# A change to a kernel

A Trainium2 kernel in raw Bass. Each change is traced through the code before it is run; then its result is given, and at the end why.

## The inputs

From the reference program:

~~~python
D_MODEL = 1024
BATCH = 1
SEQ = 1024
DEPTH = 1
HEAD_DIM = 64
N_Q_HEADS = 8
N_KV_HEADS = 2
ATTN_WIDTH = N_Q_HEADS * HEAD_DIM
KV_WIDTH = N_KV_HEADS * HEAD_DIM
CONV_WIDTH = D_MODEL - ATTN_WIDTH
MIX_WIDTH = ATTN_WIDTH + CONV_WIDTH
CONV_KERNEL = 31
WINDOW = 128
BLOCK = 128
ROPE_THETA = 10000.0
EPS = 1e-6
IN_WIDTH = ATTN_WIDTH + 2 * KV_WIDTH + ATTN_WIDTH + 2 * CONV_WIDTH + CONV_WIDTH
kernel_name = "hybrid_swa_sink_conformer_adaln"
_drawn_inputs = setup_inputs
def setup_inputs(seed: int = 0) -> dict:
    key = jax.random.key(seed)
    ks = jax.random.split(key, 16)
    f32 = jnp.float32
    n = lambda k, shape, s: jax.random.normal(k, shape, f32) * s
    return {
        "x": n(ks[0], (BATCH, SEQ, D_MODEL), 1.0),
        "c": n(ks[1], (BATCH, D_MODEL), 1.0),
        "w_ada": n(ks[2], (DEPTH, D_MODEL, 3 * D_MODEL), 0.5 * D_MODEL ** -0.5),
        "b_ada": n(ks[3], (DEPTH, 3 * D_MODEL), 0.02),
        "norm_w": 1.0 + n(ks[4], (DEPTH, D_MODEL), 0.02),
        "w_in": n(ks[5], (DEPTH, D_MODEL, IN_WIDTH), D_MODEL ** -0.5),
        "q_norm_w": 1.0 + n(ks[6], (DEPTH, HEAD_DIM), 0.02),
        "k_norm_w": 1.0 + n(ks[7], (DEPTH, HEAD_DIM), 0.02),
        "sinks": n(ks[8], (DEPTH, N_Q_HEADS), 0.5),
        "conv_w": n(ks[9], (DEPTH, CONV_KERNEL, CONV_WIDTH), CONV_KERNEL ** -0.5),
        "conv_b": n(ks[10], (DEPTH, CONV_WIDTH), 0.02),
        "ln_w": 1.0 + n(ks[11], (DEPTH, CONV_WIDTH), 0.02),
        "ln_b": n(ks[12], (DEPTH, CONV_WIDTH), 0.02),
        "w_out": n(ks[13], (DEPTH, MIX_WIDTH, D_MODEL), MIX_WIDTH ** -0.5),
    }
def setup_inputs(seed=0):
    import zlib
    import numpy as np
    out = dict(_drawn_inputs(seed))
    spreads = {}
    factors = {'b_ada': 7.04,
     'norm_w': 8.0,
     'q_norm_w': 8.0,
     'k_norm_w': 8.0,
     'sinks': 64.0,
     'conv_b': 26.486,
     'ln_w': 39.335,
     'ln_b': 40.595}
    for name, (base, spread) in spreads.items():
        noise = np.random.default_rng([zlib.crc32(name.encode()), seed]).standard_normal(out[name].shape)
        drawn = base * np.exp(spread * noise) if base else spread * noise
        out[name] = __import__('jax').numpy.asarray(drawn.astype(out[name].dtype))
    for name, factor in factors.items():
        out[name] = (out[name] * factor).astype(out[name].dtype)
    return out
~~~

## The kernel

This version passes the check below. Parts that the changes do not touch are left out, as marked.

~~~python
from contextlib import ExitStack
import numpy as np
import concourse.bass as bass
from concourse import mybir
F32 = mybir.dt.float32
F32R = mybir.dt.float32r
U8 = mybir.dt.uint8
ALU = mybir.AluOpType
ACT = mybir.ActivationFunctionType
AX = mybir.AxisListType
P = 128
D = 1024
S = 1024
HALF = 512
KT = D // P
NT = S // P
# ... lines 17 to 20 left out
TAPS = 31
PAD = TAPS - 1
ZW = S + 32
NCT = 4
EPS = 1e-6
FILL = -1.0e38
U = 256
Q0, K0, GA0, A0, G0, GB0 = 0, 512, 768, 1280, 1792, 2304
def build(nc, x, c, w_ada, b_ada, norm_w, w_in, q_norm_w, k_norm_w, sinks,
# ... lines 30 to 34 left out
    Z_AT = W_AT
# ... lines 36 to 43 left out
    lnA = at("lnA", [S], F32, Z_AT)
    lnB = at("lnB", [S], F32, Z_AT + 4096)
    vrows = at("vrows", [P], F32, Z_AT)
    cwrows = at("cwrows", [512], F32, Z_AT + 512)
# ... lines 48 to 79 left out
    ident = small("ident", [P])
    ones = small("ones", [P])
# ... lines 82 to 90 left out
    tiny = small("tiny", [12])
    ssx = small("ssx", [NT])
# ... lines 93 to 107 left out
    with ExitStack() as ctx:
        def psum(name, shape):
            return ctx.enter_context(nc.psum_tensor(name, [P] + shape, F32))
        def sem(name):
            return ctx.enter_context(nc.semaphore(name))
        pm = psum("pm", [3, HALF])
        ps = psum("ps", [2, HALF])
        tr = psum("tr", [2, HALF])
        pv = psum("pv", [HALF])
        s_vec, s_cw, s_bc, s_first = sem("s_vec"), sem("s_cw"), sem("s_bc"), sem("s_first")
        s_x = [sem(f"s_x{t}") for t in range(NT)]
        s_slab = [sem(f"s_slab{i}") for i in range(3)]
        s_raw = [sem(f"s_raw{i}") for i in range(3)]
        s_rope = sem("s_rope")
        s_xr = [sem(f"s_xr{t}") for t in range(NT)]
        s_out = sem("s_out")
        g_const, g_rsx, g_tab = sem("g_const"), sem("g_rsx"), sem("g_tab")
# ... lines 125 to 135 stand in the diff
        a_link = sem("a_link")
        g_add = [sem(f"g_add{i}") for i in range(18)]
        a_neg = sem("a_neg")
        d_cact, d_xn, d_ada, a_ab, d_hlo = sem("d_cact"), sem("d_xn"), sem("d_ada"), sem("a_ab"), sem("d_hlo")
# ... lines 140 to 147 stand in the diff
                 (w_out, U), (w_out, 0), (w_out, 2 * U), (w_out, 3 * U)]
        slots = [1, 2, 3, 1, 2, 3, 1, 2, 3, 1, 2, 3, 1, 0, 2]
        used = [10, 9, 12, 16, 31, 31, 32, 36, 40, 44, 48]
# ... lines 151 to 174 left out
        def wait_split(engine, u, p=1):
            i = pieces.index((u, p))
            if i in LATER:
                engine.wait_ge(d_wlo, LATER.index(i) + 1)
                return
            for q in range(p + 1):
                engine.wait_ge(g_add[ADDED.index(pieces.index((u, q)))], 16 * transfers(u, q))
# ... lines 182 to 209 left out
        conv_order = []
# ... lines 211 to 220 left out
        def conv_done(i, what, a=0):
            return conv_order.index((i, what, a)) + 1
# ... lines 223 to 226 left out
        conv_out = [cacc[:, 0, :], cacc[:, 1, :], z[:, 0, 0:S], z[:, 1, 0:S]]
# ... lines 228 to 234 left out
        def conv_half(i, half):
            return conv_out[i].rearrange("p (b m) -> p b m", b=2)[:, :, half * (HALF // 2):(half + 1) * (HALF // 2)]
        def swish_buffer(i, what):
            first = 0 if what == "tanh" else HALF
            return sq[1 + 2 * (i % 2)][:, first:first + HALF].rearrange("p (b m) -> p b m", b=2)
        sq = [lnbuf[:, 0, 0:S], lnbuf[:, 1, 0:S], lnA[:, :], lnB[:, :]]
# ... lines 241 to 246 stand in the diff
                    was, n = raws[r - 3]
                    if was == "g":
                        sp.wait_ge(d_gp, n + 1)
                    elif n in LATER:
                        sp.wait_ge(d_wlo, LATER.index(n) + 1)
                    else:
                        sp.wait_ge(a_neg, ADDED.index(n) + 1)
                dst = raw[:, r % 3, :]
                if kind == "g":
                    sp.dma_start(dst, w_ada[0, i * P:(i + 1) * P, 2 * D:3 * D]).then_inc(s_raw[r % 3], 16)
                    return
                u, p = pieces[i]
                for to, src in piece_source(u, p, dst.rearrange("p (k n) -> p k n", k=4)):
                    sp.dma_start(to, src).then_inc(s_raw[r % 3], 16)
            def load_slab(k, parts=(0, 1)):
                if k >= 3:
                    sp.wait_ge(p_ada, k - 2)
                for part in parts:
                    sp.dma_start(slab[:, k % 3, :, part, :],
                                 w_ada[0, :, part * D + k * P:part * D + (k + 1) * P].rearrange("(t p) n -> p t n", p=P)
# ... lines 267 to 274 stand in the diff
            load_raw(1)
            load_slab(3)
            load_slab(4)
            load_raw(2)
            load_slab(5)
# ... lines 280 to 284 left out
            for t in range(4, NT):
                sp.dma_start(xs[:, t, :], x[0, t * P:(t + 1) * P, :]).then_inc(s_x[t], 16)
            sp.dma_start(wqk[:, 0, :], q_norm_w.to_broadcast([P, DH])).then_inc(s_bc, 16)
            sp.dma_start(wqk[:, 1, :], k_norm_w.to_broadcast([P, DH])).then_inc(s_bc, 16)
            sp.dma_start(snk[:, :], sinks.to_broadcast([P, NH])).then_inc(s_bc, 16)
            def load_rope(t):
                if t:
                    sp.wait_ge(g_tab, t)
                sp.dma_start(ropr[:, :], rope_rows[t * P:(t + 1) * P, :]).then_inc(s_rope, 16)
# ... lines 294 to 310 left out
            for i in range(2 * NT + 1):
                sp.wait_ge(d_fin, i + 1)
                t, sl = i % NT, slice(i // NT * HALF, (i // NT + 1) * HALF)
                if i >= 2 * NT - 1:
                    t, sl = NT - 1, slice(HALF + (i - 2 * NT + 1) * U, HALF + (i - 2 * NT + 2) * U)
# ... lines 316 to 318 left out
        def _(gp):
            linked = [0]
            def link(ins):
                linked[0] += 1
                ins.then_inc(g_link, 1)
                gp.wait_ge(g_link, linked[0])
# ... lines 325 to 336 left out
            def w_lo(i):
                u, p = pieces[i]
                gp.wait_ge(a_neg, ADDED.index(i) + 1)
                for to, src in piece_source(u, p, whalf(i, 1)):
                    gp.dma_start(to, src, accum_op=ALU.add).then_inc(g_add[ADDED.index(i)], 16)
# ... lines 342 to 379 left out
            for n in range(12):
# ... lines 381 to 391 left out
                if b2 == 0:
                    gp.wait_ge(a_sel, 2)
# ... lines 394 to 399 left out
            w_lo(22)
            w_lo(23)
            def y_lo(i):
                k, half = y_order[i]
                gp.wait_ge(a_yhi, i + 1)
# ... lines 405 to 414 stand in the diff
            for i in range(26, 30):
                w_lo(i)
        @block.tensor
        def _(pe):
            pe.wait_ge(g_const, 4)
            pe.wait_ge(s_vec, 96)
            pe.transpose(pv[:, 0:52], vrows[0:52, :], ident[0:52, 0:52]).then_inc(p_rows, 1)
            def x_transposes(idx):
                half, k = idx // KT, idx % KT
                if k == 0:
                    pe.wait_ge(d_xn, 4 * half + 4)
                if idx >= 2:
                    pe.wait_ge(a_h32, idx - 1)
                for t in range(4):
                    last = pe.transpose(tr[:, k % 2, t * P:(t + 1) * P], xs[:, 4 * half + t, k * P:(k + 1) * P], ident[:, :])
                last.then_inc(p_xT, 1)
            def ada_bank(k):
                return pv if k % 2 == 0 else ps[:, 1, :]
# ... lines 433 to 442 stand in the diff
                    if (k, part) == (0, 0):
                        pe.wait_ge(s_first, 16)
# ... lines 445 to 457 left out
                return pe.matmul(out, hi_w, lo_x, start=False, stop=last)
            def channel_step(out, slot, col, half, k):
# ... lines 460 to 471 stand in the diff
            early = [(pm[:, 0, :], 1, 0), (pm[:, 1, :], 1, P), (pm[:, 2, :], 0, 0), (ps[:, 0, :], 0, P)]
            for k in range(KT):
                if k + 1 < KT:
                    x_transposes(k + 1)
# ... lines 476 to 478 left out
                if k % 2 == 0:
                    pe.wait_ge(d_wlo, k // 2 + 1)
                for e, (bank, slot, col) in enumerate(early):
                    last = channel_step(bank, slot, col, 0, k)
# ... lines 483 to 488 stand in the diff
                if k == 1:
                    keep_busy(ps[:, 1, 256:512], 2)
            def channel_tile(i, out, slot, col, half, each=None):
                for k in range(KT):
                    if each:
                        each(k)
                    if i == 6:
                        pe.wait_ge(d_hlo, KT + k + 1)
                    last = channel_step(out, slot, col, half, k)
                last.then_inc(p_main, 1)
# ... lines 499 to 507 stand in the diff
            channel_tile(8, pm[:, 2, :], 1, P, 1)
            pe.wait_ge(d_glu, 2)
            channel_tile(9, ps[:, 0, :], 0, P, 1)
            def bank(i):
                return pm[:, (i - 10) % 3, :]
# ... lines 513 to 608 left out
            for t in range(NT):
                ts = slice(t * P, (t + 1) * P)
                for part in range(2):
                    i = 16 + 2 * t + part
                    for k in range(KT):
# ... lines 614 to 618 left out
                        if part == 0:
                            o = bank(i).rearrange("p (s n) -> p s n", s=2)
                            w_hi, w_lo = wts[:, 2:4, 0, k, :], wts[:, 2:4, 1, k, :]
                        else:
                            o = bank(i)[:, 0:256]
                            w_hi, w_lo = wts[:, 1, 0, k, :], wts[:, 1, 1, k, :]
# ... lines 625 to 629 left out
            def gate_row():
                pe.wait_ge(d_gdiag, 1)
                pe.wait_ge(a_pt, 2 * NT)
                for half in range(2):
# ... lines 634 to 661 stand in the diff
                for half in range(2):
                    last = pe.matmul(ps[:, half, :], ones[:, :], lnbuf[:, 0, half * HALF:(half + 1) * HALF],
                                     start=True, stop=True)
                last.then_inc(p_bc, 1)
            for m in range(2 * NCT):
                n = NT + m
                for half in range(2):
                    i = 32 + 2 * m + half
                    for k in range(KT):
# ... lines 671 to 683 stand in the diff
                        if half == 0 and m % 2 == 0 and k % 4 == 0:
                            wait_split(pe, 7 + m // 2, k // 4)
                        last = channel_step(bank(i), (1 + m // 2) % 3, (m % 2) * P, half, k)
                    last.then_inc(p_main, 1)
            obanks = [tr[:, 0, :], tr[:, 1, :], pm[:, 2, :], pm[:, 0, :], pm[:, 1, :]]
# ... lines 689 to 702 left out
                pe.matmul(o, h[:, 0, k, ts], w[1], start=False, stop=False)
                return pe.matmul(o, h[:, 1, k, ts], w[0], start=False, stop=(k == KT - 1))
# ... lines 705 to 711 stand in the diff
                    pe.wait_ge(d_gate, 14 + i - 2)
                for k in range(NCT):
# ... lines 714 to 719 stand in the diff
                if i == NT:
                    wait_split(pe, 13)
# ... lines 722 to 726 left out
                last.then_inc(p_out, 1)
            for part in range(2):
                pe.wait_ge(d_o, 2 * NT - 5 + part)
                for k in range(KT):
                    last = out_half(k, part)
                last.then_inc(p_out, 1)
        @block.scalar
        def _(act):
            linked = [0]
            def link(ins):
# ... lines 737 to 746 stand in the diff
            act.wait_ge(a_cols, 1)
            act.activation(cact[:, :], cols[:, C_C:C_C + KT], ACT.Tanh, scale=0.5).then_inc(a_cols, 1)
            def sum_x(t):
                act.wait_ge(s_x[t], 16)
                if t:
                    act.wait_ge(a_ssx, t)
                act.activation(junk[:, :], xs[:, t, :], ACT.Square, accum_out=ssx[:, t:t + 1]).then_inc(a_ssx, 1)
            def w_hi(i):
                u, _ = pieces[i]
                r = raw_at["w", i]
                act.wait_ge(s_raw[r % 3], raw_due[r])
                if free[u]:
                    act.wait_ge(p_main, free[u])
                src = raw_half(i)
                act.activation(whalf(i, 0), src, ACT.Copy).then_inc(a_hi, 1)
                if i in ADDED:
                    act.activation(whalf(i, 1), src, ACT.Copy, scale=-1.0).then_inc(a_neg, 1)
            def factors(k):
                act.wait_ge(p_ada, k + 1)
                b = pv if k % 2 == 0 else ps[:, 1, :]
                act.activation(modA[:, k:k + 1], b[:, 1:2], ACT.Identity, scale=cols[:, C_NW + k:C_NW + k + 1],
                               bias=bs1[:, k:k + 1]).then_inc(a_ab, 1)
                act.activation(modB[:, k:k + 1], b[:, 0:1], ACT.Identity,
                               bias=cols[:, C_SH + k:C_SH + k + 1]).then_inc(a_ab, 1)
            def modulate(idx):
                k = idx % KT
                if 0 < idx < KT:
                    factors(k)
                act.wait_ge(p_xT, idx + 1)
                act.wait_ge(a_ab, 2 * k + 2)
                if idx >= 2:
                    act.wait_ge(d_hlo, idx - 1)
                half = idx // KT
                for dst in (h32[:, idx % 2, :], h[:, 0, k, half * HALF:(half + 1) * HALF]):
                    last = act.activation(dst, tr[:, idx % 2, :], ACT.Identity, scale=modA[:, k:k + 1],
# ... lines 782 to 795 stand in the diff
                    w_hi((k + 1) // 2)
            w_hi(4)
            w_hi(5)
            for t in range(4, NT):
                sum_x(t)
# ... lines 801 to 872 left out
            def tanh_gate(m, half):
                i = 32 + 2 * m + half
                act.wait_ge(p_main, i + 1)
                if m < NCT:
                    if m == 0:
                        act.wait_ge(d_gcol, 1)
                    if m == 2:
                        act.wait_ge(p_PV, NT)
                    if m == 3:
                        act.wait_ge(p_PT, 16)
                    dst = gb[:, m, half * HALF:(half + 1) * HALF]
                else:
                    if m > NCT:
                        act.wait_ge(d_ya, 2 * (m - NCT - 1) + half + 1)
                    dst = obuf[:, half, :]
                act.activation(dst, bank(i), ACT.Tanh, scale=0.5).then_inc(a_tanh, 1)
            for n in range(16):
                t, b2, b3, b4 = n - 1, n - 2, n - 3, n - 4
# ... lines 891 to 897 stand in the diff
                if 0 <= b3 < NT:
                    exps(b3, 0)
# ... lines 900 to 909 left out
                if n == 11:
                    tanh_gate(2, 0)
                    tanh_gate(2, 1)
                if 0 <= b3 < NT:
# ... lines 914 to 925 stand in the diff
                    w_hi(2 * n)
                    w_hi(2 * n + 1)
                if 8 <= n < 15 and n != 10:
                    tanh_gate(n - 8, 0)
                if n == 10:
                    w_hi(20)
                    w_hi(21)
                if n == 12:
# ... lines 934 to 944 stand in the diff
            def y_hi(k, half):
                sl = slice(half * HALF, (half + 1) * HALF)
                if k < NCT:
                    act.wait_ge(d_ya, 2 * k + half + 1)
                else:
                    act.wait_ge(d_yb, half * NCT + k - NCT + 1)
                act.wait_ge(p_main, 47 + half)
                act.activation(h[:, 0, k, sl], y_src(k, sl), ACT.Copy).then_inc(a_yhi, 1)
            def swish(i):
                half, ct = i // NCT, i % NCT
                act.wait_ge(d_e, i + 1)
                if i >= 2:
                    act.wait_ge(d_yb, i - 1)
                act.activation(swish_buffer(i, "tanh"), conv_half(ct, half), ACT.Tanh, scale=lnc[:, 0, ct:ct + 1],
                               bias=lnc[:, 1, ct:ct + 1])
                act.activation(swish_buffer(i, "value"), conv_half(ct, half), ACT.Identity, scale=lnc[:, 2, ct:ct + 1],
# ... lines 961 to 971 stand in the diff
                y_hi(k, 1)
            for k in range(NCT, KT):
                y_hi(k, 0)
                if k < KT - 1:
                    swish(k + 1)
# ... lines 977 to 981 left out
        def _(dve):
            linked = [0]
            def link(ins):
                linked[0] += 1
                ins.then_inc(d_link, 1)
                dve.wait_ge(d_link, linked[0])
            dve.wait_ge(a_cols, 2)
# ... lines 989 to 996 left out
            def normalize_x(t):
                dve.wait_ge(g_rsx, t + 1)
                dve.tensor_scalar(xs[:, t, :], xs[:, t, :], rsx[:, t:t + 1], None, ALU.mult).then_inc(d_xn, 1)
            def ada_sums(k, part=None):
# ... lines 1001 to 1009 left out
                for ct in range(7):
# ... lines 1011 to 1014 left out
                    else:
                        dve.wait_ge(d_ada, first + ct - 2)
                        ins = dve.scalar_tensor_tensor(out=acc, in0=src, scalar=cact[:, ct:ct + 1], in1=acc,
# ... lines 1018 to 1020 left out
                dve.tensor_tensor(ada_acc[:, k % 2, 0, cs], ada_acc[:, k % 2, 0, cs], ada_acc[:, k % 2, 1, cs],
                                  ALU.add).then_inc(d_ada, 1)
            def split_h(idx):
                half, k = idx // KT, idx % KT
                sl = slice(half * HALF, (half + 1) * HALF)
                dve.wait_ge(a_h32, idx + 1)
                dve.tensor_tensor(h[:, 1, k, sl], h32[:, idx % 2, :], h[:, 0, k, sl].bitcast(F32),
                                  ALU.subtract).then_inc(d_hlo, 1)
            def weights_lo(i):
# ... lines 1030 to 1038 stand in the diff
            ada_sums(1)
            ada_sums(2)
            for k in range(1, KT):
# ... lines 1042 to 1050 left out
            def gate_sum(i):
                r = raw_at["g", i]
                dve.wait_ge(s_raw[r % 3], raw_due[r])
                if i == 0:
                    dve.wait_ge(p_ada, KT)
                    ins = dve.tensor_scalar(gacc[:, :], raw[:, r % 3, :], cact[:, i:i + 1], None, ALU.mult)
                else:
                    dve.wait_ge(d_gp, i)
                    ins = dve.scalar_tensor_tensor(out=gacc[:, :], in0=raw[:, r % 3, :], scalar=cact[:, i:i + 1],
                                                   in1=gacc[:, :], op0=ALU.mult, op1=ALU.add)
                ins.then_inc(d_gp, 1)
            gate_sum(0)
            gate_sum(1)
# ... lines 1064 to 1071 stand in the diff
                dve.wait_ge(p_main, use + 1)
                dve.wait_ge(a_tanh, n_tanh)
                dve.scalar_tensor_tensor(out=z_parted(i, half), in0=z_parted(i, half), scalar=1.0, in1=parted(src),
                                         op0=ALU.add, op1=ALU.mult).then_inc(d_glu, 1)
            done = [0]
            def conv(n):
                for i, what, a in conv_order[done[0]:done[0] + n]:
                    even, odd = conv_out[i][:, 0:HALF], conv_out[i][:, HALF:S]
                    tmp, bias = conv_tmp[i], cols[:, C_CB + i:C_CB + i + 1]
                    if what == "even taps":
                        src, weight = z[:, i, a:a + HALF], cw[:, i, 2 * a:2 * a + 1]
                        if a == 0:
                            dve.wait_ge(d_link, pads)
                            dve.wait_ge(d_glu, (3, 4, 6, 8)[i])
                            if i:
                                dve.wait_ge(d_conv, conv_done(i - 1, "even tokens"))
                            ins = dve.tensor_scalar(even, src, weight, None, ALU.mult)
                        else:
                            dve.wait_ge(d_conv, conv_done(i, what, a - 1))
                            ins = dve.scalar_tensor_tensor(out=even, in0=src, scalar=weight, in1=even, op0=ALU.mult, op1=ALU.add)
                    elif what == "odd taps":
# ... lines 1093 to 1095 left out
                        else:
                            dve.wait_ge(d_conv, conv_done(i, what, a - 1))
                            ins = dve.scalar_tensor_tensor(out=tmp, in0=src, scalar=weight, in1=tmp, op0=ALU.mult, op1=ALU.add)
                    elif what == "both":
                        dve.wait_ge(d_conv, conv_done(i, "even taps", 15))
                        ins = dve.scalar_tensor_tensor(out=odd, in0=even, scalar=bias, in1=tmp[:, 1:HALF + 1],
                                                       op0=ALU.subtract, op1=ALU.add)
                    elif what == "even tokens":
                        dve.wait_ge(d_conv, conv_done(i, "both"))
                        ins = dve.scalar_tensor_tensor(out=even, in0=even, scalar=bias, in1=tmp[:, 0:HALF], op0=ALU.add, op1=ALU.add)
                    elif what == "fold":
                        ins = dve.tensor_tensor(z[:, i, 0:zw - 1], z[:, i, 0:zw - 1], z[:, i, zw:ZW - 1], ALU.add)
                    else:
                        src, weight = z[:, i, a:a + HALF], cws[:, i, a:a + 1] if a else cw[:, i, 0:1]
                        dve.wait_ge(d_conv, conv_done(i, what, a - 1) if a else conv_done(i, "fold"))
                        ins = dve.scalar_tensor_tensor(out=odd, in0=src, scalar=weight, in1=odd, op0=ALU.mult,
                                                       op1=ALU.add if a else ALU.subtract)
                    ins.then_inc(d_conv, 1)
                done[0] += n
            dve.wait_ge(a_cols, 3)
            dve.tensor_tensor(cws[:, :, 1:16], cw[:, :, 2:TAPS:2], cw[:, :, 1:TAPS:2], ALU.add).then_inc(d_link, 1)
            linked[0] += 1
            pads = linked[0]
# ... lines 1119 to 1130 stand in the diff
            conv(7)
            glu(3, 0, pm[:, 1, :], 14, 4)
            conv(7)
            glu(3, 1, pm[:, 2, :], 15, 8)
            dve.wait_ge(p_gcol, 1)
            dve.tensor_tensor(gcol[:, :], tr[:, 0, 0:KT], cols[:, C_GT:C_GT + KT], ALU.add).then_inc(d_gcol, 1)
            def bank(i):
                return pm[:, (i - 10) % 3, :]
            def sum_squares(t):
# ... lines 1140 to 1142 left out
                dve.tensor_reduce(ssq[:, :], rot2[:, :].rearrange("p (h d) -> p h d", d=DH), AX.X, ALU.add).then_inc(d_ss, 1)
# ... lines 1144 to 1177 left out
            def row_max(b):
# ... lines 1179 to 1190 left out
                dve.tensor_tensor(sdiff[:, :].rearrange("p (jj g jh) -> p jj g jh", jj=2, g=NKV), m,
                                  snk[:, :].rearrange("p (g jj jh) -> p jj g jh", g=NKV, jj=2), ALU.add).then_inc(d_nmx, 1)
# ... lines 1193 to 1198 left out
            def gate(m, half):
                i = 32 + 2 * m + half
                sl = slice(half * HALF, (half + 1) * HALF)
                dve.wait_ge(a_tanh, 8 + 2 * m + half + 1)
                dst = gb[:, m, sl] if m < NCT else obuf[:, half, :]
                dve.scalar_tensor_tensor(out=dst, in0=dst, scalar=1.0, in1=bank(i), op0=ALU.add,
                                         op1=ALU.mult).then_inc(d_gate, 1)
                if m >= NCT:
                    j = m - NCT
# ... lines 1208 to 1227 stand in the diff
            def scale_diagonal():
                dve.wait_ge(g_rstd, 1)
                dve.tensor_tensor(lnbuf[:, 0, 0:S].rearrange("p (t n) -> p t n", t=NT),
                                  ident[:, :].unsqueeze(1).to_broadcast([P, NT, P]),
                                  rsx[:, :].unsqueeze(2).to_broadcast([P, NT, P]), ALU.mult).then_inc(d_ldiag, 1)
            for n in range(16):
                t, b2, b3 = n - 1, n - 2, n - 3
                if n == 0:
# ... lines 1236 to 1238 left out
                    conv(5)
                if n == 11:
# ... lines 1241 to 1252 stand in the diff
                    conv(2)
                    rope_sums(t)
                    conv(1)
                    rope_scale(t)
                if n == 9:
                    conv(9)
                if n == 10:
                    dve.wait_ge(g_mask, 2 * NT - 2)
# ... lines 1261 to 1272 stand in the diff
                    if n == 7:
# ... lines 1274 to 1280 stand in the diff
                        weights_lo(15)
                    row_max(b2)
                if n == 1:
# ... lines 1284 to 1301 stand in the diff
                dve.tensor_tensor(e, e, ps[:, :, half * (HALF // 2):(half + 1) * (HALF // 2)], ALU.mult).then_inc(d_e, 1)
            def swish(i):
                half, ct = i // NCT, i % NCT
                ty = swish_buffer(i, "tanh")
                dve.wait_ge(a_ty, i + 1)
                link(dve.scalar_tensor_tensor(out=ty, in0=ty, scalar=1.0, in1=swish_buffer(i, "value"), op0=ALU.add,
                                              op1=ALU.mult))
                y = gb[:, ct, half * HALF:(half + 1) * HALF].rearrange("p (m b) -> p b m", b=2)
                dve.tensor_tensor(y, y, ty, ALU.mult).then_inc(d_yb, 1)
            def y_lo(k, half):
                dve.wait_ge(a_yhi, y_order.index((k, half)) + 1)
                sl = slice(half * HALF, (half + 1) * HALF)
                dve.tensor_tensor(h[:, 1, k, sl], y_src(k, sl), h[:, 0, k, sl].bitcast(F32), ALU.subtract).then_inc(d_ylo, 1)
            dve.wait_ge(p_bc, 1)
# ... lines 1316 to 1332 stand in the diff
                if k < KT - 1:
                    swish(k + 1)
# ... lines 1335 to 1337 left out
            for i in range(2 * NT + 1):
# ... lines 1339 to 1342 left out
                sl = slice(n * HALF + first, n * HALF + first + width)
                o = obuf[:, i % 2, first:first + width]
                dve.wait_ge(p_out, i + 1)
                dve.tensor_tensor(o, obanks[i % 5][:, first:first + width], gbc[:, sl], ALU.mult).then_inc(d_o, 1)
                dve.wait_ge(s_xr[t], 16)
                dve.wait_ge(d_o, i + 1)
                dve.tensor_tensor(xr[:, t, sl], xr[:, t, sl], o, ALU.add).then_inc(d_fin, 1)
# ... lines 1350 to 1366 left out
~~~

## The check

Each version is built for the chip and then run in the instruction-level simulator with its race detector on. The run must end, and the outputs must be finite and agree with the reference within bounds. A version can fail by a data race, a semaphore race, a deadlock, NaN or inf, wrong values, a read of memory that it has not written, or a refusal by the build. The simulator fills memory that was never written with NaN and refuses most reads of bytes that still belong to an earlier tile.

## Change 1, to the kernel above

~~~diff
--- before.py
+++ after.py
@@ -125,11 +125,11 @@
         g_rs, g_mask = sem("g_rs"), sem("g_mask")
         g_blk0, g_ylo, g_link = sem("g_blk0"), sem("g_ylo"), sem("g_link")
         d_ylo, d_fin = sem("d_ylo"), sem("d_fin")
-        d_s01, g_rstd, d_gp = sem("d_s01"), sem("g_rstd"), sem("d_gp")
+        d_sum, g_rstd, d_gp = sem("d_sum"), sem("g_rstd"), sem("d_gp")
         p_rows, p_xT, p_ada, p_main = sem("p_rows"), sem("p_xT"), sem("p_ada"), sem("p_main")
         p_gcol, p_gbc, p_T, p_S, p_PT, p_PV = sem("p_gcol"), sem("p_gbc"), sem("p_T"), sem("p_S"), sem("p_PT"), sem("p_PV")
-        p_mean, p_sq, p_var, p_bc, p_out = sem("p_mean"), sem("p_sq"), sem("p_var"), sem("p_bc"), sem("p_out")
-        a_lv, d_wlo = sem("a_lv"), sem("d_wlo")
+        p_mean, p_var, p_bc, p_out = sem("p_mean"), sem("p_var"), sem("p_bc"), sem("p_out")
+        d_wlo = sem("d_wlo")
         a_cols, a_ssx, a_h32, a_hi, a_tanh = sem("a_cols"), sem("a_ssx"), sem("a_h32"), sem("a_hi"), sem("a_tanh")
         a_v, a_pt, a_exp, a_qT, a_sel = sem("a_v"), sem("a_pt"), sem("a_exp"), sem("a_qT"), sem("a_sel")
         a_pn, a_att, a_yhi, a_gbc, a_sq, a_ty = sem("a_pn"), sem("a_att"), sem("a_yhi"), sem("a_gbc"), sem("a_sq"), sem("a_ty")
@@ -140,8 +140,8 @@
         d_glu, d_conv, d_gcol, d_ss, d_rope = sem("d_glu"), sem("d_conv"), sem("d_gcol"), sem("d_ss"), sem("d_rope")
         d_prod = sem("d_prod")
         d_cp, d_nmx, d_rden, d_gate, d_ya = sem("d_cp"), sem("d_nmx"), sem("d_rden"), sem("d_gate"), sem("d_ya")
-        d_gdiag, d_s23, d_dm, d_var, d_ldiag, d_e, d_v, d_yb, d_o, d_link = (
-            sem("d_gdiag"), sem("d_s23"), sem("d_dm"), sem("d_var"), sem("d_ldiag"), sem("d_e"), sem("d_v"),
+        d_gdiag, d_sq, d_dm, d_var, d_ldiag, d_e, d_v, d_yb, d_o, d_link = (
+            sem("d_gdiag"), sem("d_sq"), sem("d_dm"), sem("d_var"), sem("d_ldiag"), sem("d_e"), sem("d_v"),
             sem("d_yb"), sem("d_o"), sem("d_link"))
         units = [(w_in, A0), (w_in, G0), (w_in, G0 + U), (w_in, A0 + U), (w_in, Q0), (w_in, Q0 + U), (w_in, K0),
                  (w_in, GB0), (w_in, GB0 + U), (w_in, GA0), (w_in, GA0 + U),
@@ -241,6 +241,8 @@
         block = ctx.enter_context(nc.Block())
         @block.sync
         def _(sp):
+            for vec, n, k0 in ((c, 8, 0), (norm_w, 8, 8), (b_ada, 24, 16)):
+                sp.dma_start(vrows[k0:k0 + n, :], vec[0].rearrange("(r p) -> r p", p=P)).then_inc(s_vec, 16)
             def load_raw(r):
                 kind, i = raws[r]
                 if r >= 3:
@@ -267,8 +269,9 @@
                                  ).then_inc(s_first if (k, part) == (0, 0) else s_slab[k % 3], 16)
             load_slab(0, (0,))
             for t in range(4):
+                if t == 3:
+                    load_slab(0, (1,))
                 sp.dma_start(xs[:, t, :], x[0, t * P:(t + 1) * P, :]).then_inc(s_x[t], 16)
-            load_slab(0, (1,))
             load_raw(0)
             load_slab(1)
             load_slab(2)
@@ -405,10 +408,10 @@
                 sl = slice(half * HALF, (half + 1) * HALF)
                 gp.tensor_tensor(h[:, 1, k, sl], y_src(k, sl), h[:, 0, k, sl].bitcast(F32),
                                  ALU.subtract).then_inc(g_ylo, 1)
+            w_lo(24)
             gp.wait_ge(d_var, 1)
-            link(gp.tensor_scalar(tiny[:, 0:8], ssx[:, :], 1.0 / (512 * 32), EPS, ALU.mult, ALU.add))
+            link(gp.tensor_scalar(tiny[:, 0:8], ssx[:, :], 1.0 / 512, EPS, ALU.mult, ALU.add))
             gp.tensor_tensor(rsx[:, :], tiny[:, 0:8], mhalf[:, 0:8], ALU.pow).then_inc(g_rstd, 1)
-            w_lo(24)
             w_lo(25)
             for i in range(8):
                 y_lo(i)
@@ -433,10 +436,16 @@
             def keep_busy(o, n):
                 for _ in range(n):
                     pe.matmul(o, ones[:, :], ones[:, :].unsqueeze(1).to_broadcast([P, o.shape[1] // P, P]), start=True, stop=True)
+            def cw_rows():
+                pe.wait_ge(s_cw, 16)
+                for i in range(NCT):
+                    last = pe.transpose(pv[:, 64 + 32 * i:64 + 32 * i + TAPS], cwrows[0:TAPS, i * P:(i + 1) * P],
+                                        ident[0:TAPS, 0:TAPS])
+                last.then_inc(p_rows, 1)
             def ada_cols(k):
                 if k == 0:
                     pe.wait_ge(d_cact, 1)
-                    pe.wait_ge(a_cols, 3)
+                    pe.wait_ge(a_cols, 1)
                 if k >= 2:
                     pe.wait_ge(a_ab, 2 * (k - 1))
                 for part in range(2):
@@ -460,12 +469,6 @@
                 sl = slice(half * HALF, (half + 1) * HALF)
                 return three(out, wts[:, slot + 1, 0, k, col:col + P], wts[:, slot + 1, 1, k, col:col + P],
                              h[:, 0, k, sl], h[:, 1, k, sl], k == 0, k == KT - 1)
-            pe.wait_ge(s_cw, 16)
-            pe.wait_ge(a_cols, 1)
-            for i in range(NCT):
-                last = pe.transpose(pv[:, 64 + 32 * i:64 + 32 * i + TAPS], cwrows[0:TAPS, i * P:(i + 1) * P],
-                                    ident[0:TAPS, 0:TAPS])
-            last.then_inc(p_rows, 1)
             ada_cols(0)
             x_transposes(0)
             keep_busy(pm[:, 2, :], 1)
@@ -483,6 +486,7 @@
                     if k == KT - 1:
                         last.then_inc(p_main, 1)
                 if k == 0:
+                    cw_rows()
                     keep_busy(pv[:, 256:512], 1)
                     ada_cols(1)
                     keep_busy(pv[:, 256:512], 4)
@@ -499,9 +503,9 @@
             pe.wait_ge(a_ab, 16)
             wait_split(pe, 2)
             channel_tile(4, ps[:, 1, :], 2, 0, 0)
-            channel_tile(5, pv[:, :], 2, P, 0, each=lambda k: x_transposes(KT + k - 2) if k >= 2 else None)
+            channel_tile(5, pv[:, :], 2, P, 0, each=lambda k: x_transposes(KT + k - 1) if k >= 1 else None)
             pe.wait_ge(a_tanh, 1)
-            channel_tile(6, pm[:, 0, :], 1, 0, 1, each=lambda k: x_transposes(KT + k + 6) if k < 2 else None)
+            channel_tile(6, pm[:, 0, :], 1, 0, 1, each=lambda k: x_transposes(KT + k + 7) if k < 1 else None)
             pe.wait_ge(a_tanh, 2)
             channel_tile(7, pm[:, 1, :], 0, 0, 1)
             pe.wait_ge(d_glu, 1)
@@ -634,28 +638,16 @@
                     last = pe.matmul(tr[:, half, :], ones[:, :], gdiag[:, 4 * half:4 * half + 4, :], start=True, stop=True)
                 last.then_inc(p_gbc, 1)
             def ln_mean():
-                pe.wait_ge(d_s01, 1)
-                pe.wait_ge(d_s23, 1)
+                pe.wait_ge(d_sum, 3)
                 pe.wait_ge(d_cp, 14)
                 for half in range(2):
-                    sl = slice(half * HALF, (half + 1) * HALF)
-                    pe.matmul(ps[:, half, :], ones[:, :], lnA[:, sl], start=True, stop=False)
-                    last = pe.matmul(ps[:, half, :], ones[:, :], lnB[:, sl], start=False, stop=True)
+                    last = pe.matmul(ps[:, half, :], ones[:, :], lnA[:, half * HALF:(half + 1) * HALF], start=True, stop=True)
                 last.then_inc(p_mean, 1)
-            def ln_squares():
-                pe.wait_ge(a_sq, NCT)
-                pe.wait_ge(d_dm, NCT)
-                for half in range(2):
-                    sl = slice(half * HALF, (half + 1) * HALF)
-                    for ct in range(NCT):
-                        last = pe.matmul(ps[32 * ct:32 * ct + 32, half, :], ones[:, 0:32], sq[ct][:, sl],
-                                         start=True, stop=True)
-                last.then_inc(p_sq, 1)
             def ln_var():
-                pe.wait_ge(a_lv, 1)
+                pe.wait_ge(d_sq, NCT - 1)
                 pe.wait_ge(a_att, NT)
                 for t in range(NT):
-                    last = pe.matmul(pv[:, t:t + 1], lnA[:, t * P:(t + 1) * P], ones[:, 0:1], start=True, stop=True)
+                    last = pe.matmul(pv[:, t:t + 1], sq[0][:, t * P:(t + 1) * P], ones[:, 0:1], start=True, stop=True)
                 last.then_inc(p_var, 1)
             def ln_scale():
                 pe.wait_ge(d_ldiag, 1)
@@ -671,13 +663,11 @@
                         attention_step(n, half * KT + k)
                         if (m, half, k) == (6, 0, 0):
                             gate_row()
-                        if (m, half, k) == (5, 1, 7):
+                        if (m, half, k) == (5, 1, 5):
                             ln_mean()
-                        if (m, half, k) == (6, 1, 2):
-                            ln_squares()
+                        if (m, half, k) == (6, 0, 7):
+                            ln_var()
                         if (m, half, k) == (6, 1, 6):
-                            ln_var()
-                        if (m, half, k) == (7, 0, 6):
                             ln_scale()
                         if k == 0:
                             wait_bank(i)
@@ -705,7 +695,7 @@
             def wait_y(k, half):
                 pe.wait_ge(g_ylo if k < NCT else d_ylo, y_order.index((k, half)) % 8 + 1)
             wait_split(pe, 11)
-            wait_split(pe, 12)
+            wait_split(pe, 12, 0)
             pe.wait_ge(a_gbc, 1)
             for i in range(5):
                 if i >= 2:
@@ -714,6 +704,7 @@
                     if i % 4 == 0:
                         wait_y(k, i // 4)
                     out_step(i, k)
+            wait_split(pe, 12)
             for i in range(2 * NT - 1):
                 if i >= 5:
                     pe.wait_ge(d_o, i - 4)
@@ -737,10 +728,8 @@
                 linked[0] += 1
                 ins.then_inc(a_link, 1)
                 act.wait_ge(a_link, linked[0])
-            k0 = 0
-            for vec, n in ((c, 8), (norm_w, 8), (b_ada, 24), (conv_b, 4), (ln_w, 4), (ln_b, 4)):
+            for vec, n, k0 in ((conv_b, 4, 40), (ln_w, 4, 44), (ln_b, 4, 48)):
                 act.dma_start(vrows[k0:k0 + n, :], vec[0].rearrange("(r p) -> r p", p=P)).then_inc(s_vec, 16)
-                k0 += n
             act.dma_start(cwrows[0:TAPS, :], conv_w[0]).then_inc(s_cw, 16)
             act.wait_ge(p_rows, 1)
             act.activation(cols[:, :], pv[:, 0:52], ACT.Copy).then_inc(a_cols, 1)
@@ -782,14 +771,14 @@
                                           bias=modB[:, k:k + 1])
                 last.then_inc(a_h32, 1)
             act.wait_ge(g_const, 4)
+            for t in range(4):
+                sum_x(t)
+            factors(0)
+            w_hi(0)
+            modulate(0)
             act.wait_ge(p_rows, 2)
             act.activation(cw[:, :, :], pv[:, 64:192].rearrange("p (i t) -> p i t", t=32)[:, :, 0:TAPS], ACT.Copy,
                            scale=0.5).then_inc(a_cols, 1)
-            for t in range(4):
-                sum_x(t)
-            w_hi(0)
-            factors(0)
-            modulate(0)
             for k in range(1, KT):
                 modulate(k)
                 if k in (1, 3, 5):
@@ -891,7 +880,7 @@
                 if 0 <= b4 < NT:
                     copy_pt(b4, 0)
                     copy_pt(b4, 1)
-                if n > 8 and n != 11:
+                if 8 < n < 15 and n != 11:
                     tanh_gate(n - 9, 1)
                 if 0 <= t < NT:
                     squares_v(t)
@@ -914,12 +903,6 @@
                     normalize(b3)
                 if 0 <= b2 < NT:
                     copy_scores(b2, 1)
-                if n == 14:
-                    for ct in range(NCT):
-                        act.wait_ge(d_dm, ct + 1)
-                        if ct == 2:
-                            act.wait_ge(p_mean, 1)
-                        act.activation(sq[ct], conv_out[ct], ACT.Square).then_inc(a_sq, 1)
                 if n == 7:
                     w_hi(15)
                 if 8 <= n < 10:
@@ -934,11 +917,15 @@
                     w_hi(22)
                     w_hi(23)
                 if n == 13:
+                    for ct in range(NCT):
+                        act.wait_ge(d_dm, ct + 1)
+                        if ct == 2:
+                            act.wait_ge(p_mean, 1)
+                        act.activation(sq[ct], conv_out[ct], ACT.Square).then_inc(a_sq, 1)
+                if n == 13:
                     w_hi(24)
+                if n == 14:
                     w_hi(25)
-                if n == 14:
-                    act.wait_ge(p_sq, 1)
-                    act.activation(lnA[:, :].rearrange("p (a n) -> p a n", a=2), ps[:, :, :], ACT.Copy).then_inc(a_lv, 1)
                     act.wait_ge(p_gbc, 1)
                     act.wait_ge(p_PV, NT)
                     act.activation(gbc[:, :].rearrange("p (a n) -> p a n", a=2), tr[:, :, :], ACT.Copy).then_inc(a_gbc, 1)
@@ -961,11 +948,12 @@
                                bias=lnc[:, 3, ct:ct + 1]).then_inc(a_ty, 1)
             swish(0)
             swish(1)
+            tanh_gate(6, 1)
+            swish(2)
             tanh_gate(7, 0)
+            swish(3)
             for k in range(NCT):
                 y_hi(k, 0)
-            swish(2)
-            swish(3)
             tanh_gate(7, 1)
             swish(4)
             for k in range(NCT):
@@ -1030,9 +1018,10 @@
                 dve.wait_ge(a_hi, i + 1)
                 dve.tensor_tensor(whalf(i, 1), raw_half(i), whalf(i, 0).bitcast(F32), ALU.subtract).then_inc(d_wlo, 1)
             ada_sums(0, 0)
-            for t in range(3):
-                normalize_x(t)
+            normalize_x(0)
+            normalize_x(1)
             ada_sums(0, 1)
+            normalize_x(2)
             normalize_x(3)
             weights_lo(0)
             split_h(0)
@@ -1064,8 +1053,10 @@
             gate_sum(2)
             for idx in range(KT, 2 * KT):
                 split_h(idx)
-                if idx < KT + 5:
+                if idx < KT + 3:
                     gate_sum(idx - KT + 3)
+            gate_sum(6)
+            gate_sum(7)
             dve.memset(z[:, :, :].rearrange("p c (b m) -> p c b m", b=2)[:, :, :, 0:PAD // 2], 0.0).then_inc(d_link, 1)
             linked[0] += 1
             def glu(i, half, src, use, n_tanh):
@@ -1119,12 +1110,12 @@
             glu(0, 0, pm[:, 2, :], 2, 1)
             glu(1, 0, ps[:, 0, :], 3, 2)
             glu(0, 1, pm[:, 1, :], 7, 5)
-            conv(26)
-            glu(1, 1, ps[:, 0, :], 9, 6)
-            conv(3)
+            conv(20)
             weights_lo(6)
             weights_lo(7)
-            conv(15)
+            conv(6)
+            glu(1, 1, ps[:, 0, :], 9, 6)
+            conv(18)
             glu(2, 0, pm[:, 2, :], 12, 3)
             conv(7)
             glu(2, 1, pm[:, 0, :], 13, 7)
@@ -1208,20 +1199,25 @@
                     dve.wait_ge(d_gate, 2 * m + half + 1)
                     dve.wait_ge(a_att, NT)
                     dve.tensor_tensor(att[:, j, sl], att[:, j, sl], obuf[:, half, :], ALU.mult).then_inc(d_ya, 1)
-            def s01():
-                dve.wait_ge(d_conv, conv_done(1, "summed taps", 15))
-                dve.wait_ge(p_PV, NT)
-                dve.tensor_tensor(lnA[:, :], conv_out[0], conv_out[1], ALU.add).then_inc(d_s01, 1)
-            def s23():
-                dve.wait_ge(d_conv, len(conv_order))
-                dve.wait_ge(p_PV, NT)
-                dve.tensor_tensor(lnB[:, :], conv_out[2], conv_out[3], ALU.add).then_inc(d_s23, 1)
+            def channel_sum(i):
+                dve.wait_ge(d_conv, conv_done(i, "summed taps", 15))
+                if i == 1:
+                    dve.wait_ge(p_PV, NT)
+                else:
+                    dve.wait_ge(d_sum, i - 1)
+                dve.tensor_tensor(lnA[:, :], conv_out[0] if i == 1 else lnA[:, :], conv_out[i], ALU.add).then_inc(d_sum, 1)
             def minus_mean():
                 dve.wait_ge(p_mean, 1)
                 for ct in range(NCT):
                     dve.scalar_tensor_tensor(out=conv_out[ct], in0=ps[:, :, :].rearrange("p a n -> p (a n)"),
                                              scalar=-1.0 / 512, in1=conv_out[ct], op0=ALU.mult,
                                              op1=ALU.add).then_inc(d_dm, 1)
+            def square_sums():
+                for ct in range(1, NCT):
+                    dve.wait_ge(a_sq, ct + 1)
+                    if ct > 1:
+                        dve.wait_ge(d_sq, ct - 1)
+                    dve.tensor_tensor(sq[0], sq[0], sq[ct], ALU.add).then_inc(d_sq, 1)
             def variances():
                 dve.wait_ge(p_var, 1)
                 dve.tensor_copy(ssx[:, :], pv[:, 0:NT]).then_inc(d_var, 1)
@@ -1241,12 +1237,11 @@
                     dve.wait_ge(g_mask, 2 * NT)
                     conv(5)
                     gate(2, 0)
-                if n == 15:
-                    scale_diagonal()
-                if n > 8:
+                if 8 < n < 15:
                     gate(n - 9, 1)
                 if n == 13:
                     minus_mean()
+                    square_sums()
                 if 0 <= t < NT:
                     sum_squares(t)
                     rope_products(t)
@@ -1261,12 +1256,13 @@
                     conv(4)
                 if 0 <= b3 < NT:
                     denominators(b3)
-                    conv(1)
+                    if n > 3:
+                        conv(2)
                 if n == 10:
-                    conv(15)
+                    conv(9)
                 if n == 11:
                     conv(12)
-                    s01()
+                    channel_sum(1)
                 if 0 <= b2 < NT:
                     if b2:
                         previous_keys(b2, 0)
@@ -1274,7 +1270,7 @@
                         weights_lo(14)
                         conv(2)
                     else:
-                        conv(4)
+                        conv(5 if n == 3 else 4)
                     if b2:
                         previous_keys(b2, 1)
                     if n == 7:
@@ -1284,18 +1280,21 @@
                     conv(4)
                 if 8 <= n < 15 and n != 10:
                     if n == 12:
-                        conv(len(conv_order) - done[0])
+                        conv(len(conv_order) - done[0] - 5)
+                        channel_sum(2)
+                    if n == 14:
+                        variances()
+                        scale_diagonal()
                     gate(n - 8, 0)
                 if n == 11:
                     conv(8)
                 if n == 12:
-                    s23()
+                    conv(5)
+                    channel_sum(3)
                     dve.wait_ge(p_PT, 16)
                     dve.wait_ge(p_T, NT)
                     dve.tensor_tensor(gdiag[:, :, :], ident[:, :].unsqueeze(1).to_broadcast([P, KT, P]),
                                       gcol[:, :].unsqueeze(2).to_broadcast([P, KT, P]), ALU.mult).then_inc(d_gdiag, 1)
-                if n == 14:
-                    variances()
             def normed(i):
                 half, ct = i // NCT, i % NCT
                 e = conv_half(ct, half)
@@ -1316,17 +1315,18 @@
             normed(0)
             normed(1)
             normed(2)
+            normed(3)
             swish(0)
-            normed(3)
-            gate(7, 0)
+            gate(6, 1)
             swish(1)
             normed(4)
             swish(2)
+            gate(7, 0)
             swish(3)
+            normed(5)
+            normed(6)
             gate(7, 1)
-            normed(5)
             swish(4)
-            normed(6)
             normed(7)
             for k in range(NCT, KT):
                 y_lo(k, 0)
~~~

### Trace

1. The hunks, in order.
- Semaphores: `d_s01`, `d_s23`, `p_sq`, `a_lv` go; `d_sum`, `d_sq` come.
- SP: takes over three `vrows` loads (rows 0 to 39, `s_vec`); slab (0,1) moves ahead of `xs[3]`.
- Pool: `w_lo(24)` moves before the `d_var` wait; the scale becomes `1/512`.
- PE: the `cwrows` transposes into `pv[:, 64:...]` become `cw_rows()`, called at k == 0 of the early loop; `ada_cols(0)` waits `a_cols` 1 instead of 3.
- PE: `x_transposes` inside tiles 5 and 6 shift by one k.
- PE: `ln_mean` reads `lnA` only; `ln_squares` goes; `ln_var` reads `sq[0]`; all are called earlier; `wait_split(pe, 12)` is split in two.
- ACT: three `vrows` loads stay (rows 40 to 51); the `cw` copy out of `pv` moves after `modulate(0)`; the squares move to n == 13, `w_hi(25)` to n == 14; the `lnA` copy goes; `tanh_gate(6, 1)` moves into the tail.
- DVE: reordered `normalize_x`, `gate_sum`, `glu`, `conv` counts; new `channel_sum`, `square_sums`; `variances`, `scale_diagonal` at n == 14; tail reordered.

2. `s_vec`. Rows 0-7, 8-15, 16-39 from SP and 40-43, 44-47, 48-51 from ACT are the offsets of the old running `k0`. Six DMAs give 96, and PE waits `s_vec` 96, the full count.

3. `pv` at the start. Its shape is `[P, 512]` fp32, 2 KiB per partition, exactly one bank. PE's order is now: rows transpose (`p_rows` 1), `ada_cols(0)` into `pv` (`p_ada` 1), `x_transposes(0)`, then trip k = 0: `x_transposes(1)`, four `channel_step`, `cw_rows()` (`p_rows` 2), `keep_busy(pv[:, 256:512], 1)`, `ada_cols(1)` into `ps[:, 1]`, `keep_busy(pv[:, 256:512], 4)`. ACT's order is: `cols` copy (`a_cols` 1), tanh (2), `sum_x(0..3)`, `factors(0)`, `w_hi(0)`, `modulate(0)`, wait `p_rows` 2, `cw` copy (`a_cols` 3).
Is `ada_cols(0)` safe with `a_cols` 1? The only earlier reader of `pv` is the `cols` copy, which gives that increment. Closed.

4. Does `cw_rows` meet `factors(0)`, which reads `pv[:, 0:2]`? At k = 0 PE passes `pe.wait_ge(d_wlo, k // 2 + 1)` = 1. `weights_lo(0)` waits `a_hi` 1, given by `w_hi(0)`, and the diff puts `w_hi(0)` after `factors(0)` on ACT. That is a chain through ACT's queue, with no printed wait on `a_ab`. Any `d_hlo` wait for k = 0 would sit in the left-out lines 476 to 478. No finding is drawn here.

5. Does the `cw` copy meet PE's next writes? ACT runs
`act.wait_ge(p_rows, 2)` and then `act.activation(cw[:, :, :], pv[:, 64:192]...`.
The increment comes from the last transpose of `cw_rows`. PE's very next instruction is
`pe.matmul(o, ones[:, :], ..., start=True, stop=True)` with `o = pv[:, 256:512]`.
`keep_busy` contains no wait. `ada_cols(1)` skips both `k == 0` and `k >= 2`. Its part loop (lines 445 to 457 left out) feeds from `ada_sums`, which DVE runs before its `wait_ge(a_cols, 3)`. Four more matmuls into `pv[:, 256:512]` follow.
Before the change `pe.wait_ge(a_cols, 3)` stood in `ada_cols(0)`, so the copy had completed before any of these writes. The diff lowers it to 1, and no new `a_cols` 3 wait on PE appears in any hunk.
Columns 64:192 and 256:512 are disjoint. The Trainium skill's page "PSUM — Partial Sum Buffer" states that two engines on one bank and quadrant collide even at disjoint columns, and that guarding goes by bank, not by address. The read covers 128 partitions, and `ones[:, :]` has 128 columns, so the writes cover all four quadrants. Nothing orders the read against these five matmuls: a bank conflict, present on every schedule as a missing edge.

6. `ada_cols(2)` writes `pv` after `a_ab` >= 2·(2−1) = 2, which is `factors(0)` and precedes the `cw` copy. ACT could still be reading when it writes, unless a left-out wait such as one on `d_hlo` for `modulate(1)` covers it. This is a second possible conflict in the same bank.

7. Deadlock at the start? ACT's wait on `p_rows` 2 needs PE's trip 0, which needs `d_wlo` 1 (from `w_hi(0)`) and `split_h(0)` (from `modulate(0)`); ACT issues both before the wait. `x_transposes(1)` has idx 1 and waits on no `a_h32`. No cycle forms.

8. Shifted transposes. Tile 5 with k = 1..7 gives idx 8..14, tile 6 with k = 0 gives idx 15. Idx 8 waits `d_xn` 8 and `a_h32` 7; idx 15 waits `a_h32` 14. All eight are issued once and in order, each with its own guard on `tr`.

9. `gate_sum`. Calls are 0, 1, 2, then 3, 4, 5 for idx 8..10, then 6, 7. Each after the first waits `d_gp` i, so the chain holds.

10. Conv counts. First block: old 26+3+15 = 44, new 20+6+18 = 44. In the loop the old terms were 8×1, 15 at n = 10 and 4 at n = 3, total 27; the new are 7×2, 9 and 5, total 28. One more op runs early, and the remainder at n = 12 with the final `conv(5)` absorbs it. Whether `channel_sum(2)` finds conv 2 finished five ops before the end depends on `conv_order`, lines 211 to 220, left out.

11. Layer-norm values. `lnA` = out0+out1 (`d_sum` 1), +out2 (waits 1), +out3 (waits 2); `ln_mean` waits 3. `sq[2]` is `lnA`, written only after `p_mean` 1. `square_sums` gives `d_sq` 1..3 and `ln_var` waits 3. A matmul of `sq[0]` against `ones[:, 0:1]` sums 128 partitions of four tiles, 512 channels, so `1/512` is right. `scale_diagonal` overwrites `lnbuf[:, 0]` = `sq[0]` after `g_rstd`, which follows `d_var` and `p_var`.

12. The removed `pe.wait_ge(d_dm, NCT)` guarded `ps` against `minus_mean`. `ln_scale` now writes `ps` after `d_ldiag`, which descends from `a_sq` 4 and so from `d_dm` 4. Covered by that chain.

13. Gates. `tanh_gate(6, 1)` and `gate(6, 1)` leave n = 15 together and precede (7, 0) and (7, 1), so `a_tanh` = 8+2m+half+1 still counts 22, 23, 24. In the tail, ACT `swish(2)` needs `d_yb` 1, given by DVE `swish(0)`; DVE `swish(2)` needs `a_ty` 3; `gate(7, 0)` needs a tanh issued before ACT `swish(3)`, which needs `d_yb` 2 from DVE `swish(1)`. The waits resolve.

14. Weighing. Step 5 is certain from printed lines and lies in the first trip of the early loop, ahead of everything in steps 8 to 13. Steps 4 and 6 are possible faults of the same kind, and step 10 is open but later. The version is expected to fail with a PSUM bank conflict between ACT's `cw` copy and PE's `keep_busy` matmuls into `pv`.

Verdict before the run: it fails with a data race (chance of passing: 14 in 100).

### Result

The version failed with a data race.

~~~text
PsumBankConflict: PSUM bank conflict (core 0): Activation READ(pv) and the earlier PE WRITE(pv) both use PSUM bank 7, partitions 0-31, and nothing orders them: the earlier instruction is PE instruction #44 and engine Activation is only synchronized with PE instructions through #35.
Prior Instruction I-629 :  PE Matmult out=[dt.float32@pv_set+256:[[512, 128], [1, 256]]] in=[dt.float32@ones_86_set:[[128, 128], [0, 2], [1, 128]], dt.float32@ones_86_set:[[128, 128], [1, 128]]] start_tensor_calc=True stop_tensor_calc=True tile_size=(128, 128) tile_position=(0, 0) 
Current Instruction I-2802 : ACT Activation wait:S[p_rows]>=2 out=[dt.float32@cw_89_set:[[124, 128], [1, 124]]] in=[dt.float32@pv_set+64:[[512, 128], [32, 4], [1, 31]], 0, 0.5, 0] func=ActivationFunctionType.Copy  update:S[a_cols]++1
~~~

## Trying a fix

Step 5 found it: PE #44, the write at `pv+256`, is a `keep_busy` matmul, and Activation's `pv+64` read, waiting `p_rows` 2, is synchronized only through #35. PE needs `a_cols` 3 after `cw_rows()`, before `keep_busy`; waiting earlier would deadlock. It covers step 6 too.

~~~diff
--- before.py
+++ after.py
@@ -488,4 +488,5 @@
                 if k == 0:
                     cw_rows()
+                    pe.wait_ge(a_cols, 3)
                     keep_busy(pv[:, 256:512], 1)
                     ada_cols(1)
~~~

The `cw` copy gives the third `a_cols` increment, so every later PE write to `pv` follows its read. PE has already issued the `p_rows` 2 increment, and ACT needs nothing later from PE to reach the copy, so no cycle forms. The moved loads and the later start of `ada_cols(0)` stay. The main risk is a second fault in the reordered convolution or layer-norm steps, whose `conv_order` is left out. Chance of passing: 80 in 100.

The patched version passed the check.

The pass confirms that `pe.wait_ge(a_cols, 3)` after `cw_rows()` closes the reported conflict, and no second fault shows; it tests no hunk alone, and the patched version was not run on a chip. The patch cures the fault and keeps the change. The try's words "later start of `ada_cols(0)`" are wrong: the change lets `ada_cols(0)` start earlier, at `a_cols` 1 instead of 3 and before the `cwrows` transposes, and the patch keeps that. The first filler writes `pv` and has to wait for the copy; the patch also holds back `ada_cols(1)`, which writes `ps[:, 1]` and does not need the wait. With that filler outside `pv`, the wait could stand after `ada_cols(1)`.

## Why change 1 failed

The Trainium skill's page "PSUM — Partial Sum Buffer" decides it: two engines on one bank and quadrant collide even at disjoint columns. Before the change, `pe.wait_ge(a_cols, 3)` in `ada_cols(0)` protected these lines. On a chip, if the two overlap in time (not run), that page says the run ends with status 1004 and the colliding read can return wrong `cw` values.

The trace in hindsight. The forecast was right, and step 5 decided it. Step 4's doubt, `cw_rows` against `factors(0)`, needed no left-out lines: the printed chain orders the two, since PE waits `d_wlo` 1, `weights_lo(0)` waits `a_hi` 1, and the activation in `w_hi(0)` that gives it follows `factors(0)` in ACT's queue. Step 6's `ada_cols(2)` conflict was not reported; the added wait covers it, and whether it existed alone is not run. Step 10's doubt about `channel_sum(2)` rested on the left-out `conv_order`; the pass settles it for the check. Step 5's remark on `ada_cols(1)` also leaned on left-out lines.

To carry over. When a change moves a PSUM evacuation later or lowers the wait that covered it, list every matmul into the same bank and a quadrant that the reader touches after the producer's increment, warm-up fillers at other columns included, and find for each a wait, direct or through a chain of other waits, that orders it after the reader's completion.
